# A change to a kernel

A Trainium2 kernel in Tile. Each change is traced through the code before it is run; then its result is given, and at the end why.

## The inputs

From the reference program:

~~~python
D_MODEL = 2048
BATCH = 1
SEQ = 256
DEPTH = 1
PLE_DIM = 256
D_FF = 5632
RET_HEADS = 8
RET_DK = 128
RET_DV = 256
RET_CHUNK = 128
RET_THETA = 10000.0
ATT_HEADS = 16
ATT_KV_HEADS = 4
ATT_DH = 64
WINDOW = 128
ATT_BLOCK = 128
ROPE_THETA = 500000.0
ROPE_DIMS = ATT_DH // 4
LN_EPS = 1e-5
GN_EPS = 1e-5
RET_QK = RET_HEADS * RET_DK
RET_V = RET_HEADS * RET_DV
ATT_Q = ATT_HEADS * ATT_DH
ATT_KV = ATT_KV_HEADS * ATT_DH
IN_SIZES = (RET_QK, RET_QK, RET_V, RET_V, ATT_Q, ATT_KV, ATT_KV, D_MODEL, D_MODEL)
D_IN = sum(IN_SIZES)
SPLIT_POINTS = tuple(int(v) for v in np.cumsum(IN_SIZES)[:-1])
kernel_name = "hybrid_retention_swa_sink_macaron_deepnorm"
_drawn_inputs = setup_inputs
def setup_inputs(seed: int = 0) -> dict:
    key = jax.random.key(seed)
    ks = jax.random.split(key, 20)
    f32 = jnp.float32
    beta = (8.0 * DEPTH) ** -0.25
    def nrm(k, shape, scale):
        return jax.random.normal(k, shape, f32) * scale
    x = jax.random.normal(ks[0], (BATCH, SEQ, D_MODEL), f32)
    p = jax.random.normal(ks[1], (DEPTH, BATCH, SEQ, PLE_DIM), f32)
    offset = jax.random.randint(ks[2], (BATCH, 1), 0, 4096, dtype=jnp.int32)
    positions = offset + jnp.arange(SEQ, dtype=jnp.int32)[None, :]
    ln_g = 1.0 + nrm(ks[3], (DEPTH, 4, D_MODEL), 0.02)
    ln_b = nrm(ks[4], (DEPTH, 4, D_MODEL), 0.02)
    w_ffn1_gu = nrm(ks[5], (DEPTH, D_MODEL, 2 * D_FF), D_MODEL ** -0.5)
    w_ffn1_down = nrm(ks[6], (DEPTH, D_FF, D_MODEL), beta * D_FF ** -0.5)
    w_in = nrm(ks[7], (DEPTH, D_MODEL, D_IN), D_MODEL ** -0.5)
    ret_gn_g = 1.0 + nrm(ks[8], (DEPTH, RET_V), 0.02)
    att_sinks = nrm(ks[9], (DEPTH, ATT_HEADS), 1.0)
    w_ret_out = nrm(ks[10], (DEPTH, RET_V, D_MODEL), RET_V ** -0.5)
    w_att_out = nrm(ks[11], (DEPTH, ATT_Q, D_MODEL), ATT_Q ** -0.5)
    w_mix_out = nrm(ks[12], (DEPTH, D_MODEL, D_MODEL), beta * D_MODEL ** -0.5)
    w_ffn2_gu = nrm(ks[13], (DEPTH, D_MODEL, 2 * D_FF), D_MODEL ** -0.5)
    w_ffn2_down = nrm(ks[14], (DEPTH, D_FF, D_MODEL), beta * D_FF ** -0.5)
    w_ple_gate = nrm(ks[15], (DEPTH, D_MODEL, D_MODEL), D_MODEL ** -0.5)
    w_ple_proj = nrm(ks[16], (DEPTH, PLE_DIM, D_MODEL), beta * PLE_DIM ** -0.5)
    return {"x": x, "p": p, "positions": positions, "ln_g": ln_g, "ln_b": ln_b,
            "w_ffn1_gu": w_ffn1_gu, "w_ffn1_down": w_ffn1_down, "w_in": w_in,
            "ret_gn_g": ret_gn_g, "att_sinks": att_sinks, "w_ret_out": w_ret_out,
            "w_att_out": w_att_out, "w_mix_out": w_mix_out, "w_ffn2_gu": w_ffn2_gu,
            "w_ffn2_down": w_ffn2_down, "w_ple_gate": w_ple_gate, "w_ple_proj": w_ple_proj}
def setup_inputs(seed=0):
    import zlib
    import numpy as np
    out = dict(_drawn_inputs(seed))
    spreads = {}
    factors = {}
    for name, (base, spread) in spreads.items():
        noise = np.random.default_rng([zlib.crc32(name.encode()), seed]).standard_normal(out[name].shape)
        drawn = base * np.exp(spread * noise) if base else spread * noise
        out[name] = __import__('jax').numpy.asarray(drawn.astype(out[name].dtype))
    for name, factor in factors.items():
        out[name] = (out[name] * factor).astype(out[name].dtype)
    return out
~~~

## The kernel

This version passes the check below. Parts that the changes do not touch are left out, as marked.

~~~python
from contextlib import ExitStack
import concourse.bass as bass
import concourse.tile as tile
from concourse import mybir
from concourse._compat import with_exitstack
from concourse.masks import make_identity
F32 = mybir.dt.float32
F32R = mybir.dt.float32r
I32 = mybir.dt.int32
AF = mybir.ActivationFunctionType
ALU = mybir.AluOpType
PSUM = bass.MemoryType.PSUM
P = 128
S = 256
D = 2048
FF = 5632
HR, DK, DV = 8, 128, 256
HA, HKV, DH = 16, 4, 64
WINDOW = 128
ALPHA = 2.0**0.25
LN_EPS = 1e-5
GN_EPS = 1e-5
KD = D // P
KF = FF // P
HELD_MIX = 4
FRONT = 6
WARM = 19
BUSY = 12, 2
FRONT_PAIRS = 3
# ... lines 30 to 35 stand in the diff
BIG = 3.0e38
MAGIC = 12582912.0
INV_2PI = 0.15915494309189535
TWO_PI = (6.283203125, -1.7814338207244873e-05, -3.4824552130885422e-09, 2.489120021209601e-13)
@with_exitstack
def layer(ctx: ExitStack, tc: tile.TileContext, io):
    nc = tc.nc
    sync, act, dve, pool, pe = nc.sync, nc.scalar, nc.vector, nc.gpsimd, nc.tensor
    const = ctx.enter_context(tc.tile_pool(name="const", bufs=1))
    big = ctx.enter_context(tc.tile_pool(name="big", bufs=1))
    slots = ctx.enter_context(tc.tile_pool(name="slots", bufs=SLOTS))
    small = ctx.enter_context(tc.tile_pool(name="small", bufs=3))
    dram = ctx.enter_context(tc.tile_pool(name="dram", bufs=1, space=bass.MemoryType.DRAM))
    psum = ctx.enter_context(tc.tile_pool(name="psum", bufs=8, space=PSUM))
    def bank(name):
        return psum.tile([P, 512], F32, tag="ps", name=name)
    def banks(name):
        return [bank(name + str(j)) for j in range(2)]
    def slot(shape, dt, name):
        return slots.tile(shape, dt, tag="slot", name=name)
    def half(name):
        return slot([P, 2, 256], F32, name)
    plan = []
    def chunk_of(key):
        name, at = key[0], key[1:]
        if name.endswith("_gu"):
            j, gu, c = at
            w = io[name][2 * j : 2 * j + 2, gu, c // 2, :, c % 2 * 2 : c % 2 * 2 + 2, :]
            return w.rearrange("g p k n -> p g (k n)")
        if name[-1] == "2":
            j, c = at
            w = io[name[:-1]][j : j + 2, c // 2, :, c % 2 * 2 : c % 2 * 2 + 2, :]
            return w.rearrange("g p k n -> p g (k n)")
        return io[name][at]
    def split(dst_hi, dst_lo, src, lo_engine=None):
        act.copy(dst_hi, src)
        (lo_engine or dve).tensor_tensor(dst_lo, src, dst_hi, ALU.subtract)
    class Chunk:
        def __init__(self, key, pieces=1, queue=None):
            src = chunk_of(key)
            self.key, self.paired = key, key[0].endswith("_gu") or key[0][-1] == "2"
            self.name = "_".join(map(str, key))
            self.raw = slot(list(src.shape), F32, "r" + self.name)
            n = src.shape[2] // pieces
            self.parts = [slice(j * n, j * n + n) for j in range(pieces)]
            for at in self.parts:
                (queue or sync).dma_start(self.raw[:, :, at], src[:, :, at])
        def make_hi(self):
            self.hi, self.lo = (slot(list(self.raw.shape), F32R, w + self.name) for w in "hl")
        def make_part(self, at):
            split(self.hi[:, :, at], self.lo[:, :, at], self.raw[:, :, at])
        def make(self):
            self.make_hi()
            split(self.hi, self.lo, self.raw)
        def of(self, v, kk):
            if self.paired:
                return v.rearrange("p g (k n) -> p g k n", k=2)[:, :, kk, :]
            return v[:, kk, :]
        def columns(self, kk):
            return self.of(self.hi, kk), self.of(self.lo, kk)
    class Single:
        loads, makes, keeps, time = 1, 2, 2, 12
        def __init__(self, key):
            self.key = key
        def load(self, **how):
            self.chunk = Chunk(self.key, **how)
        def make(self):
            self.chunk.make()
    class Seven:
        loads, makes, keeps, time = 2, 6, 7, 21
        def __init__(self, key, other):
            self.key, self.other = key, other
        def load(self):
            self.a, self.b = Chunk(self.key), Chunk(self.other)
        def make(self):
            a, b = self.a, self.b
            nm = a.name
            b11, b21, b12, b22 = a.of(a.raw, 0), a.of(a.raw, 1), b.of(b.raw, 0), b.of(b.raw, 1)
            u, v = (slot([P, 2, 512], F32, w + nm) for w in "uv")
            def shaped(x):
# ... lines 116 to 134 left out
        loads, makes, keeps, time = 6, 3, 7, 21
# ... lines 136 to 192 left out
    def fill(must=False):
        while True:
# ... lines 195 to 203 left out
            first = loaded[0] if loaded else plan[0] if plan else None
            queued += sum(u.time for u in loaded)
            if plan and queued < room["far"] and plan[0].loads + first.makes <= left:
# ... lines 207 to 228 left out
        room.update(slots=n, ahead=ahead, far=far)
# ... lines 230 to 270 left out
    def features_out(groups, n_k, rhs, before=None):
# ... lines 272 to 276 left out
    class Sum:
        def __init__(self, ap, n):
            self.ap, self.n, self.left = ap, n, n
        def add(self, left, right):
# ... lines 281 to 284 left out
            first = self.left == self.n
            self.left -= 1
            pe.matmul(o, al, bh, start=first, stop=False)
# ... lines 288 to 295 left out
    def tokens_out(key, n_k, lhs, ps, n=512, before=None):
# ... lines 297 to 309 left out
    def block(name, units, keys, lhs, forms, sums, fold, before=None):
        sevens = [p for kind, p in units if kind != "P"]
        if sevens:
            p1, p6, p7, q5 = (Sum(bank(f"{name}s{j}"), len(sevens)) for j in range(4))
        for j, (kind, p) in enumerate(units):
# ... lines 315 to 332 left out
            if p == sevens[-1]:
# ... lines 334 to 338 left out
            if p == sevens[-1]:
# ... lines 340 to 360 left out
    def units_of(order, sevens, ahead=()):
        sevens, ahead = list(sevens), list(ahead)
        plain = [p for p in range(KD // 2) if p not in sevens + ahead]
        of = {"S": sevens, "D": ahead, "P": plain}
        return [(kind, of[kind].pop(0)) for kind in order]
# ... lines 366 to 383 left out
    def paired_out(key, n_k, lhs, ps, before=None):
# ... lines 385 to 473 left out
        at = slice(k0 % 8 * P, (k0 % 8 + nk) * P)
# ... lines 475 to 477 left out
        at = slice(k0 % 8 * P, (k0 % 8 + nk) * P)
# ... lines 479 to 483 left out
        ps = bank(f"lnps{i}{t}{k0}").rearrange("p (a b) -> p a b", a=4)[:, :nk]
# ... lines 485 to 493 left out
    class Norm:
# ... lines 495 to 518 left out
        def more(self, t, c):
            ln_normal(self.y, t, *self.mvr[t], *self.vectors, 4 * c, 4)
        def turn(self, t, c):
            args = self.y, t, self.i, self.new
            if c < 3 and (t, c + 1) != self.put_off:
                self.more(t, c + 1)
# ... lines 525 to 530 left out
        def follow(self, n, events):
            while events and events[0][0] == n:
# ... lines 533 to 537 left out
                elif what == "more":
                    self.more(*self.put_off)
# ... lines 540 to 564 left out
        def first(self, steps, lhs, sums, events):
# ... lines 566 to 595 left out
            raw, pt = p_raws.pop(), slot([P, 2, 512], F32R, "pt")
            split(pt[:, :, :S], pt[:, :, S:], raw)
            p_parts.append(pt)
    def put_by(blks, between):
        pt = p_parts.pop()
        lhs = lambda k: (pt[:, k, :S], pt[:, k, S:])
        done_blks = []
        for j, blk in enumerate(blks):
            u = take(("w_pp", blk, 0))
            ps = banks(f"pp{blk}")
            sums = [Sum(b, 2) for b in ps]
            for t in range(2):
                tokens_chunk(u.chunk, 0, lhs, sums, (t,))
                if t:
                    done(u)
                between(2 * j + t + 1)
            done_blks.append((blk, ps))
        for blk, ps in done_blks:
            v = slot([P, 2, 512], F32, f"pps{blk}")
            for t in range(2):
                act.copy(v[:, t], ps[t])
            pp[blk] = dram.tile([P, 2, 512], F32, name=f"ppd{blk}")
            sync.dma_start(pp[blk], v)
    ident = const.tile([P, P], F32, name="ident")
    make_identity(nc, ident)
    cst = const.tile([P, 6], F32, name="cst")
    newton = cst[:, 4:6]
    mask = const.tile([P, 384], F32, name="mask")
    gn = const.tile([P, KD], F32, name="gn")
    sink = const.tile([P, HA], F32, name="sink")
    trig = {}
    few = const.tile([P, 3], F32, name="few")
    warm = few[:, 0:1]
    roots = {LN_EPS: few[:, 1:2], 4 * LN_EPS: few[:, 2:3]}
    ht = big.tile([P, KD, 512], F32R, tag="ht", name="xt")
    def load_constants():
        act.dma_start(cst, io["cst"])
        act.dma_start(mask, io["mask"])
        act.dma_start(gn, io["gn"])
        act.dma_start(sink, io["att_sinks"].broadcast_to([P, HA]))
    x_columns = [
        io["x"][0, :, c * 512 : (c + 1) * 512].rearrange("(t p) n -> p t n", t=2) for c in range(4)
    ]
    rows = {i: [dram.tile([P, 2, 512], F32, name=f"y{i}{c}") for c in range(4)] for i in range(2)}
    def rotary_table(nm):
        inv, sgn = (0, 2) if nm == "r" else (1, 3)
        pos_i = slot([P, S], I32, "pos_i" + nm)
        act.dma_start(pos_i, io["positions"].broadcast_to([P, S]))
        pos = slot([P, S], F32, "pos" + nm)
        yield
        dve.tensor_copy(pos, pos_i)
        table = slot([P, 2, S], F32, "trig" + nm)
        cos, sin = trig[nm] = table[:, 0, :], table[:, 1, :]
        w = slot([P, 4, S], F32, "rot" + nm)
        ang, n, na, nb = (w[:, j, :] for j in range(4))
        dve.tensor_scalar(ang, pos, cst[:, inv : inv + 1], None, ALU.mult)
        dve.tensor_scalar(n, ang, INV_2PI, MAGIC, ALU.mult, ALU.add)
        dve.tensor_scalar(n, n, MAGIC, None, ALU.subtract)
        dve.tensor_scalar(na, n, 1.0 / 2048.0, MAGIC, ALU.mult, ALU.add)
        dve.tensor_scalar(na, na, MAGIC, 2048.0, ALU.subtract, ALU.mult)
        dve.tensor_tensor(nb, n, na, ALU.subtract)
        yield
        for who, j in ((na, 0), (nb, 0), (na, 1), (nb, 1), (na, 2), (nb, 2), (na, 3)):
            dve.scalar_tensor_tensor(ang, who, -TWO_PI[j], ang, ALU.mult, ALU.add)
            if who is nb:
                yield
        yield
        dve.tensor_scalar(n, ang, 3.1415925, -3.1415925, ALU.min, ALU.max)
        yield
        act.activation(nb, n, AF.Sin)
        yield
        dve.tensor_scalar(sin, nb, cst[:, sgn : sgn + 1], None, ALU.mult)
        dve.tensor_scalar(na, ang, 1.5707963267948966, None, ALU.add)
        dve.tensor_scalar(n, na, 3.141592653589793, -6.283185307179586, ALU.is_gt, ALU.mult)
        dve.tensor_tensor(na, na, n, ALU.add)
        dve.tensor_scalar(na, na, 3.1415925, -3.1415925, ALU.min, ALU.max)
        yield
        act.activation(cos, na, AF.Sin)
        yield
    def gu_units(name, j):
# ... lines 676 to 690 stand in the diff
        )
        while sevens or plain:
            for kind, of in (("S", sevens), ("P", plain)):
                if of:
                    first.append((kind, of.pop(0)))
        plain = [p for p in range(KF // 2) if p // 2 not in SEVEN_DOWN]
        second = [("P", p) for p in plain[:2]]
        rest = plain[2:]
        for g in SEVEN_DOWN:
            for e in range(2):
                second += [("S", 2 * g + e), ("P", rest.pop(0))]
        return first, second + [("P", p) for p in rest[:-n_held]], rest[-n_held:]
    def down_keys(name, b):
        return lambda n, p: (name + "_down", 2 * b + n, p)
# ... lines 705 to 711 stand in the diff
    def ffn(name, i, ht, norm, keep, residual, keepers, away):
        if i == 0:
            slots_for_weights(9)
        rhs = lambda k: (ht[:, k, :S], ht[:, k, S:])
        raws = []
        made = {}
        def forms(p):
            return made[p // 2](p % 2)
        def turned(j, v):
            raw = slot([P, 4, S], F32, f"{name}a{j}")
            raws.append(raw)
            ps = banks(f"{name}t{j}")
            for k in range(4):
                for t in range(2):
                    at = slice(k % 2 * S + t * P, k % 2 * S + t * P + P)
                    pe.transpose(ps[k // 2][:, at], v[:, t, k * P : (k + 1) * P], ident)
            for h in range(2):
                act.copy(raw[:, 2 * h : 2 * h + 2], ps[h].rearrange("p (b n) -> p b n", b=2))
        acts = {}
        def convert(g):
            hi, lo = (slot([P, 4, S], F32R, f"{name}a{w}{g}") for w in "hl")
            split(hi, lo, raws[g])
            acts[g] = hi, lo
        for j in range(KF // 4):
            pg, pu = banks(f"{name}g{j}"), banks(f"{name}u{j}")
            units = gu_units(name, j)
            n_of = {(0, 0): KD, (0, 1): KD, (1, 0): KD, (1, 1): KD}
            for kind, p in units:
                if kind != "P":
                    for at in ((0, 0), (0, 1), (1, 0)):
                        n_of[at] -= 1
                    n_of[1, 1] -= 2
            sums = [[Sum((pg, pu)[n][t], n_of[t, n]) for n in range(2)] for t in range(2)]
            got = []
            if norm is not None and j == 0:
                front, units = units[:FRONT_PAIRS], units[FRONT_PAIRS:]
                steps = [(gu_keys(name, 0)(n, p), 2 * p, n) for _, p in front for n in range(2)]
                norm.first(steps, rhs, sums, (
                    (3, (1, 0)), (5, "more"), (5, (1, 1)), (7, (0, 2)), (8, (1, 2)), (9, (0, 3)), (10, (1, 3)), (10, "go"),
                ))
                slots_for_weights(24)
            def before(u, j=j, offset=KD // 2 - len(units)):
                u += offset
                if j == 0 and norm is None and u % 2 == 0:
                    first_chunk(u // 2)
                    if u == 6:
                        slots_for_weights(24)
                    if u == 2:
                        load_constants()
                if j == 0 and u == 7:
                    for g in sorted({p // 2 for p in SEVEN}):
                        hi, lo = (slot([P, 8, P], F32R, f"{name}f{w}{g}") for w in "hl")
                        made[g] = seven_forms(keep[g], hi, lo)
                    if name == "f2":
                        g = AHEAD[1][0] // 2
                        made[g] = forms_of([ht[:, 4 * g : 4 * g + 4, :]], f"{name}f{g}")
                if name == "f2" and j in AHEAD and u == 0:
                    slots_for_weights(AHEAD_SLOTS - j)
                if j == KF // 4 - 1 and u in (4, 6):
                    convert(u // 2 - 2)
            block(f"{name}{j}", units, gu_keys(name, j), rhs, forms, sums, lambda *a: got.extend(seven_common(*a)), before)
            if got:
                g, v = got
                for x, ps in ((g, pg), (v, pu)):
                    for t in range(2):
                        dve.tensor_tensor(x[:, t], x[:, t], ps[t], ALU.add)
                act.activation(g, g, AF.Silu)
                dve.tensor_tensor(v, g, v, ALU.mult)
            else:
                v = slot([P, 2, 512], F32, f"{name}v{j}")
                for t in range(2):
                    act.activation(v[:, t], pg[t], AF.Silu)
                for t in range(2):
                    dve.tensor_tensor(v[:, t], v[:, t], pu[t], ALU.mult)
            later(2, lambda j=j, v=v: turned(j, v))
        stats = small.tile([P, 2, 4, 6], F32, tag="stats", name=name + "st", bufs=1)
        def others(n, ahead=45):
            slots_for_weights(SLOTS - 4 - n - (2 if lazy else 0), ahead, max(90, ahead + 12))
        lhs = lambda k: tuple(a[:, k % 4, :] for a in acts[k // 4])
# ... lines 791 to 797 stand in the diff
            n_of[b] = {(t, n): KF - (2 * s if t and n else s) for t in range(2) for n in range(2)}
        def fold(b):
            def f(*a):
                e, w = seven_common(*a)
                for x, v in ((y[2 * b], e), (y[2 * b + 1], w)):
                    dve.scalar_tensor_tensor(x, x, 2.0 * ALPHA, v, ALU.mult, ALU.add)
            return f
        def before_unit(u):
            if u == 0 and name == "f1":
                lazy.append(rotary_table("r"))
            g = u // 2 + 2
            others(2 * KF // 4 - max(0, KF // 4 - 1 - g) + (2 if u >= 10 else 0))
            if u % 2 == 0:
                if 2 <= u < 2 + 2 * len(SEVEN_DOWN):
                    at = u // 2 - 1
                    made[SEVEN_DOWN[at]] = seven_forms(raws[SEVEN_DOWN[at]], space[:, 2 * at], space[:, 2 * at + 1])
                if g < KF // 4:
                    convert(g)
            if u in (11, 12):
                y[u - 11] = load_columns(residual, u - 11, name + "y")
        pn = [banks(f"{name}d{n}") for n in range(2)]
        sums = [[Sum(pn[n][t], n_of[0][t, n]) for n in range(2)] for t in range(2)]
        block(f"{name}d0", first, down_keys(name, 0), lhs, forms, sums, fold(0), before_unit)
        for n in range(2):
            for t in range(2):
                dve.tensor_tensor(y[n][:, t], y[n][:, t], pn[n][t], ALU.add)
        for n in range(2):
            block_stats(stats, y, n)
        last_ahead = 136
        last = {}
        for at, (kind, p) in enumerate(second + [("P", p) for p in held]):
            last[p // 2] = at
        def before_unit(u):
            others(2 * sum(at >= u for at in last.values()) + (4 if u < 12 else 9), 45 if u < len(second) - 5 else last_ahead)
            if u in (11, 12):
                y[u - 9] = load_columns(residual, u - 9, name + "y")
            if u == 13:
                load_for_norm(i)
            if u == len(second) - 1:
                make_for_norm()
                quiet(i < 2)
        pt_ = [banks(f"{name}e{t}") for t in range(2)]
        sums = [[Sum(pt_[t][n], n_of[1][t, n]) for n in range(2)] for t in range(2)]
        block(f"{name}d1", second, down_keys(name, 1), lhs, forms, sums, fold(1), before_unit)
        slots_for_weights(27, last_ahead, last_ahead + 24)
        steps = [(down_keys(name, 1)(n, p), 2 * p, n) for n in range(2) for p in held]
        def combine(sl, p):
            dve.tensor_tensor(sl, sl, p, ALU.add)
        norm = Norm((2, 3), sums, combine, y, stats, i, 4 * LN_EPS, keepers, away, (0, 3))
        if i < 2:
            events = ((8, (0, 0)), (10, (0, 1)), (11, (0, 2)), (12, "make"), (12, "make"), (12, "sums"))
            norm.run(steps, lhs, events, (0, 1), 4)
        else:
            norm.run(steps, lhs, ((9, (0, 0)), (11, (0, 1))))
        return norm
    def joined(ps, name, dst=None):
        lo = half(name + "lo")
        v = half(name + "v") if dst is None else dst
        for f in range(2):
            act.copy(lo[:, f], ps[f][:, S:])
            dve.tensor_tensor(v[:, f], ps[f][:, :S], lo[:, f], ALU.add)
        return v
    def rotate(ps, name, dst, cos, sin, shuffle):
        q = joined(ps, name)
        qs = half(name + "sh")
        dve.stream_shuffle(qs, q, shuffle)
        c, s = (v[:, None, :].broadcast_to([P, 2, S]) for v in (cos, sin))
        dve.tensor_tensor(q, q, c, ALU.mult)
        dve.tensor_tensor(qs, qs, s, ALU.mult)
        dve.tensor_tensor(dst, q, qs, ALU.add)
    SH_R = [(i + 16) % 32 for i in range(32)]
    SH_A = [i + 8 if i < 8 else i - 8 if i < 16 else i for i in range(32)]
    GATE_UNITS = units_of("PPSSPSSP", (0, 1, 2, 3))
    RET_UNITS = units_of("PPPSPSPP", (0, 1))
    gate_keys = lambda b: lambda n, p: ("w_in_f2", 29 + 4 * b + 2 * n, p)
    ret_keys = lambda b: lambda n, p: ("w_ret2", 4 * b + 2 * n, p)
    def plan_mixers():
        plan_tokens(("w_rv", 0), KD)
        for grp in range(8):
            plan_features([("w_in_f", grp)], KD)
# ... lines 878 to 899 left out
    def mixers(ht, norm, residual, keepers, away):
# ... lines 901 to 914 left out
        ps = banks("rv0")
        sums = [[Sum(ps[t], KD)] for t in range(2)]
        norm.first([(("w_rv", 0, c), 2 * c, 0) for c in range(FRONT)], rhs, sums, (
            (5, (1, 0)), (6, (1, 1)), (8, (1, 2)), (8, "more"), (9, (1, 3)), (10, (0, 3)), (10, "go"),
# ... lines 919 to 926 left out
        ahead = [(gu_keys("f2", j)(0, p), gu_keys("f2", j)(1, p)) for j in AHEAD for p in AHEAD[j]]
# ... lines 928 to 1046 left out
        ps = banks("av")
# ... lines 1048 to 1140 left out
        at = [[] for _ in range(40)]
# ... lines 1142 to 1223 left out
        ps = banks("mo3")
        sums = [[Sum(ps[t], KD)] for t in range(2)]
        make_for_norm()
        first = KD // 2 - HELD_MIX
        slots_for_weights(26, 136, 160)
        for c in range(first):
# ... lines 1230 to 1233 left out
        steps = [(("w_mix", 3, c), 2 * c, 0) for c in range(first, KD // 2)]
# ... lines 1235 to 1237 left out
    def embedding(ht, norm, y):
        stats = small.tile([P, 2, 4, 6], F32, tag="stats", name="plst", bufs=1)
        def finish(blk, ps, sg, t, pieces=1):
# ... lines 1241 to 1312 left out
        for blk in range(4):
# ... lines 1314 to 1317 left out
            if blk == 0:
# ... lines 1319 to 1321 left out
                norm.first(steps, lhs, [[s] for s in sums], (
                    (1, (0, 2)), (1, "sums"), (5, (1, 0)), (6, (1, 1)), (7, (1, 2)), (7, "more"), (8, (1, 3)),
# ... lines 1324 to 1365 left out
    def load_x_chunk(c):
# ... lines 1367 to 1373 left out
        for at in parts:
# ... lines 1375 to 1381 left out
        first, second = (u.chunk for u in ready)
        split_x(c, parts[0])
        first.make_part(first.parts[0])
        split_x(c, parts[1])
        first.make_part(first.parts[1])
        for at in second.parts:
            second.make_part(at)
# ... lines 1389 to 1393 left out
        ps = bank("warm")
        for _ in range(WARM):
            pe.transpose(ps[:, :P], ident, ident)
    with tc.manual_schedule():
# ... lines 1398 to 1401 left out
        plan_ffn("f1")
# ... lines 1403 to 1405 left out
        plan_ffn("f2")
        for blk in range(4):
            plan_tokens(("w_pg", blk), KD)
        kept = sorted({p // 2 for p in SEVEN})
        warm_up()
        norm = ffn("f1", 0, ht, None, x_parts, x_columns, (), rows[0])
        norm = mixers(norm.new, norm, rows[0], kept, rows[1])
        norm = ffn("f2", 2, norm.new, norm, norm.keep, rows[1], (), None)
        embedding(norm.new, norm, norm.y)
        assert not (plan or loaded or ready or side or lazy) and not room["used"]
def kernel(**inputs):
# ... lines 1417 to 1438 left out
    order = lane // 32 * 16 + lane % 16 + 64 * half_of
    rq, rk = (w.reshape(D, HR, DK)[:, :, order].reshape(D, HR * DK) for w in (rq, rk))
# ... lines 1441 to 1500 left out
~~~

## The check

Each version is built for the chip and then run in the instruction-level simulator with its race detector on. The run must end, and the outputs must be finite and agree with the reference within bounds. A version can fail by a data race, a semaphore race, a deadlock, NaN or inf, wrong values, a read of memory that it has not written, or a refusal by the build. The simulator fills memory that was never written with NaN and refuses most reads of bytes that still belong to an earlier tile. Tile gives a tile its slot at its first write; tiles of one tag take their slots in the order in which the code first writes them, while other ready work may be reordered; a deadlock over slots is found when the kernel is built. The race detector takes semaphore waits and drains, with what follows from them, as order. Queue order serves between TensorE's matmuls and transposes, except in the row-tile case below; on another engine it does not order a compute instruction's write after an earlier compute instruction's read, whatever the distance. It also counts as data races, when nothing orders them, two engines on one PSUM bank and 32-partition quadrant, reads included; two matmuls from different row tiles of one tiling mode into one bank and quadrant; and two Pool instructions in which different Q7 cores both read or both write the same 16 partitions, the cores being counted from each operand's start partition. A wait on an engine's compute instruction covers its earlier compute instructions. Most reads of SBUF or PSUM bytes last written under another tensor's name are refused, padding included.

## Change 1, to the kernel above

~~~diff
--- before.py
+++ after.py
@@ -30,6 +30,7 @@
 HELD_PAIRS = 2, 3
 SLOTS = 46
 SEVEN = (0, 1, 2, 3)
+MORE = {"f1": (3, 7), "f2": (9,)}
 AHEAD = {1: (4, 5), 2: (4,), 3: (4, 5), 4: (4,), 5: (4, 5), 7: (4, 5)}
 AHEAD_SLOTS = 32
 SEVEN_DOWN = (6, 7, 8, 9)
@@ -676,15 +677,18 @@
         if j == 0:
             return [("P", p) for p in range(KD // 2)]
         if name == "f2" and j in AHEAD:
-            return units_of(*(("PPSDSDSP", SEVEN[:3]) if j % 2 else ("PPSSDSSP", SEVEN)), AHEAD[j])
-        order = "PPSSPSSP" if j % 2 == 0 else "PPSPSPSP"
+            order = ("PSDSSDSP" if j in MORE[name] else "PPSDSDSP") if j % 2 else "PPSSDSSP"
+            return units_of(order, SEVEN[: order.count("S")], AHEAD[j])
+        order = "PPSSPSSP" if j % 2 == 0 or j in MORE[name] else "PPSPSPSP"
         return units_of(order, SEVEN[: order.count("S")])
     def gu_keys(name, j):
         return lambda n, p: (name + "_gu", j, n, p)
-    def down_units(n_held):
+    def down_units(n_held, more):
         first = [("P", p) for p in range(2 * SEVEN_DOWN[0])]
         g = SEVEN_DOWN[0]
         sevens = [2 * h for h in SEVEN_DOWN[:3]] + [2 * SEVEN_DOWN[2] + 1, 2 * SEVEN_DOWN[3]]
+        if more:
+            sevens.append(2 * SEVEN_DOWN[3] + 1)
         plain = [p for p in range(2 * g, KF // 2) if p not in sevens]
         plain = [p for p in plain if p < 2 * SEVEN_DOWN[2]] + sorted(
             (p for p in plain if p >= 2 * SEVEN_DOWN[2]), key=lambda p: p < 2 * SEVEN_DOWN[3] + 2
@@ -705,7 +709,7 @@
     def plan_ffn(name):
         for j in range(KF // 4):
             block_units(gu_units(name, j), gu_keys(name, j))
-        first, second, held = down_units(HELD_PAIRS[name == "f2"])
+        first, second, held = down_units(HELD_PAIRS[name == "f2"], name == "f1")
         block_units(first, down_keys(name, 0))
         block_units(second, down_keys(name, 1))
         plan.extend(Single(down_keys(name, 1)(n, p)) for n in range(2) for p in held)
@@ -791,7 +795,7 @@
         y = {}
         space = big.tile([P, 2 * len(SEVEN_DOWN), 8, P], F32R, tag="ht", name=name + "forms")
         made = {}
-        first, second, held = down_units(HELD_PAIRS[name == "f2"])
+        first, second, held = down_units(HELD_PAIRS[name == "f2"], name == "f1")
         n_of = {}
         for b, units in enumerate((first, second + [("P", p) for p in held])):
             s = sum(kind == "S" for kind, p in units)
~~~

### Trace

1. Hunks in diff order.
   - `MORE` is a new dictionary: `"f1": (3, 7)` and `"f2": (9,)`.
   - `gu_units`: the order strings change for some odd blocks `j`. This touches the unit kinds, the weight plan, the four extra banks of a seven block and the `slot` tag.
   - `down_units(n_held, more)`: pair 19 (`2 * SEVEN_DOWN[3] + 1`) joins the sevens of `first` when `more` is set.
   - `plan_ffn` and `ffn`: both pass `name == "f1"` as `more`.

2. `gu_units`, f1, by hand. KF // 4 = 11, so `j` runs 0..10, and KD // 2 = 8 pairs.
   - j=0 returns eight P, as before.
   - j=1 is odd and not in (3, 7): "PPSPSPSP", three S, so SEVEN[:3] = (0,1,2) and five plain pairs 3..7. The string has five P.
   - j=3: "PPSSPSSP" has four S and four P. `units_of` gets sevens (0,1,2,3) and plain [4,5,6,7], and every pop succeeds.
   - j=7 is the same, and j=10 is even and unchanged.
   
   No list runs short, and all eight pairs appear once.

3. `gu_units`, f2.
   - j in AHEAD is 1,2,3,4,5,7, and `MORE["f2"]` holds only 9. "PSDSSDSP" is therefore never selected.
   - Odd ones get "PPSDSDSP" with count 3, hence SEVEN[:3], as before, with two D from (4,5).
   - j=2 and j=4 get "PPSSDSSP": four S, one D, three P against pairs 5,6,7.
   - j=9 is not in AHEAD and gets "PPSSPSSP" with four S and four plain.
   
   The names passed are "f1" and "f2", so `MORE[name]` has no missing key. j=9 alone changes in f2.

4. Does pair 3 at j=3, 7 and 9 have its forms? `made` is filled at `if j == 0 and u == 7` for `{p // 2 for p in SEVEN}` = {0, 1}. `forms(3)` is `made[1](1)`, which the even blocks j=2 and onward already call. The bytes are written in block 0, before any of the new uses. The question closes at that loop.

5. Do the accumulation counts follow? `n_of` starts at KD = 16 and is reduced per non-P unit by 1 for three outputs and by 2 for `(1, 1)`. At j=3 that gives 12, 12, 12 and 8. Even blocks with the same string use the same numbers. The extra sums take `len(sevens)` = 4. A seven thus leaves one add in three outputs and none in (1,1), consistent with `n_of`. The start flag is `self.left == self.n`, taken on the first addition. The first unit in these blocks is P, which reaches all four outputs.

6. `down_units` for f1. KF // 2 = 22.
   - `first` begins with P0..P11.
   - Sevens before: [12, 14, 16, 17, 18]; after: [12, 14, 16, 17, 18, 19].
   - Plain before: [13,15] + [20,21,19], where 19 sorts last because `p < 20` is true. After: [13,15,20,21].
   - The `while sevens or plain` loop gives S12 P13 S14 P15 S16 P20 S17 P21 S18 S19. The guard `if of:` handles the empty plain list on the last two trips.
   
   The total is 12 + 10 = 22 units, each pair once. `second` is built from `SEVEN_DOWN` and `n_held`, without `more`, and does not change.

7. Sums of block d0. s = 6, so `n_of[0]` is 44 - 6 = 38 for three outputs and 44 - 12 = 32 for (1,1). By hand: 16 P units give 32 to every output, and 6 S units give one more to three outputs, which is 38, 38, 38 and 32. The last add to (1,1) is now at P21 and the other three end at S19. Each `Sum` counts its own `left`, so the different ends do no harm. s for block d1 is 8 as before.

8. Is a form for pair 19 written in time? `before_unit` makes `made[SEVEN_DOWN[at]]` at u = 2, 4, 6, 8 for groups 6, 7, 8, 9, from `raws`, into `space[:, 2 * at]` and `space[:, 2 * at + 1]`. Group 9 is made at u=8 and S19 is unit 21. `made[9](1)` is also what block d1 calls for its own S19 in the unchanged code. The new read is of written bytes.

9. What does the lost P19 leave behind? `acts[9]` is still produced by `convert(9)` at u=14 (g = 7 + 2). The `others` count still reserves two slots for group 9. No tile is read unwritten by this.

10. The block now ends in S, which no earlier block did: gate and gu orders end in P. Could the fold be lost or late? The printed `if p == sevens[-1]` stands in `block` twice, and its bodies are left out. `sevens[-1]` is 19, met at the last trip of the enumeration. Callers need the fold complete on return, since `if got:` tests it directly after `block`. The condition itself does not mention a following unit. Whether a hidden body postpones something to the next trip is not shown.

11. Operands of the fold: `fold(0)` reads `y[0]` and `y[1]`, loaded by `if u in (11, 12)`, well before unit 21. After the block, `y[n][:, t] + pn[n][t]` follows the fold in program order. Both write the same `y` tile on `dve`, and Tile orders that by its access history.

12. PSUM banks: `pn` takes four and p1, p6, p7, q5 take four, total 8 of `bufs=8`. Block d1 first writes `pt_` at its first P. In the traced order the fold and the four `pn` additions come before that write, so the banks' releases depend only on earlier work. The later fold may delay d1's start, but it makes no cycle. The transposes of `turned(10)` come from `later(2, ...)`; their raws must exist by `convert(10)` at u=16, and nothing moves in units 0..11.

13. Slots. At u=21, `others(2*11 - 0 + 2)` gives 46 - 4 - 24 = 18, or 16 while `lazy` holds something. S18 kept is 7, and S19 during its making needs 2 + 6 = 8: together 15, within 16. Is the room otherwise respected? The fill line tests `plan[0].loads + first.makes <= left`, so the plan waits rather than overcommits. The fold's outputs fall in the reserve of 4, as they did after S18. At d1's u=0 the room is 46 - 4 - 26 = 16, so the boundary is not looser than before. For the new gu blocks, two S in a row is the pattern of every even block.

14. Plan against use: `plan_ffn` and `ffn` call the same `gu_units` and `down_units` with equal arguments, so the keys that are taken match the order planned, and the closing assertion on an empty plan is not disturbed.

15. Precision: the seven-product form is already applied to 8 pairs in d1 and 4 per even gu block. Three more gu units and one down unit enlarge the same rounding slightly; nothing printed makes a new order of error.

16. Weighing. No printed line yields a race, an unwritten read, a wrong count or a shape error. The riskiest new point is the final S19 in d0 with its fold at the end of the block; `if p == sevens[-1]` and the caller's immediate `if got:` close it as far as the printed lines go. Next is slot room at the SS end, closed by the 15 of 16 count. The forecast is a pass, with residual doubt over the omitted body of `block` and the fill loop.

Verdict before the run: it passes the check (chance of passing: 80 in 100).

### Result

The version passed the check.

## Why change 1 passed

A near version deadlocked:

~~~text
DeadlockException: Deadlock detected!
Tile f2t20_14296 (needed by I-14298, InstMatmult from kernel.py::731) is waiting for a slot of tag 'ps' of pool 'psum' (bufs=8); all of that tag's slots are held by f23s0_14197, f23s1_14198, f23s2_14199, f23s3_14200, f2g30_14193, f2g31_14194, f2u30_14195, f2u31_14196.
If the tiles on a line above must be live at the same time, raise bufs= for their tag or give some of them another tag.
  line 1501, in kernel: with tile.TileContext(nc) as tc:
~~~

From that version to this one:

~~~diff
--- before.py
+++ after.py
@@ -31,5 +31,5 @@
 SLOTS = 46
 SEVEN = (0, 1, 2, 3)
-MORE = {"f1": (3, 7), "f2": (3, 7, 9)}
+MORE = {"f1": (3, 7), "f2": (9,)}
 AHEAD = {1: (4, 5), 2: (4,), 3: (4, 5), 4: (4,), 5: (4, 5), 7: (4, 5)}
 AHEAD_SLOTS = 32
~~~

The place that could break is the start of a gu block with sevens. Such a block holds `pg`, `pu` (four banks) and four more for `p1, p6, p7, q5`, which is all eight of `bufs=8`. The previous block's `turned` needs two banks as well, and it is deferred by `later(2, ...)`. Two leading P units leave four banks free while it runs.

The near version lists 3 under `MORE["f2"]`, so f2 block 3 takes "PSDSSDSP" and its first seven comes second. The message shows the result. `f23s0` to `f23s3`, with `f2g30`, `f2g31`, `f2u30` and `f2u31`, hold every slot, and `f2t20`, the transposes of block 2, waits. `pg` and `pu` are read only after `block` returns, and the four sums are read no earlier than the last seven, as `if p == sevens[-1]:` suggests. None of the eight has been freed when the transposes need their banks. The message reports the eight-slot limit and names the eight holders. The body of `later` is left out, so the exact unit at which the transposes run is not printed.

Here `"f2": (9,)` keeps "PSDSSDSP" unselected: blocks 3 and 7 take "PPSDSDSP", and f2 block 9 and f1 blocks 3 and 7 take "PPSSPSSP". All begin with PP.

On a chip. No chip run of this version is shown, and a pass in the simulator leaves that open.

The trace in hindsight. The forecast was right. Step 3 decided it by showing that "PSDSSDSP" is never selected, but it drew nothing from the leading letters. Step 12 adds up to eight banks for the d0 block only, and never adds the two of `turned` to a gu block's eight.

Step 16 is false in "the caller's immediate `if got:`", and step 10 leans on the same test: d0 passes `fold(0)` and its caller goes straight to the `pn` additions. Step 13's "every even block" and step 15's "4 per even gu block" are false for j=0, which is eight P. Steps 10 and 13 rested on left-out parts of `block` and `fill`. The pass settles the doubts over the final S19 and slot room in the simulator.

To carry over. When a unit order is changed in a block whose sums fill all eight PSUM slots, count also the banks of work deferred from the block before, and check that enough plain units still precede the first seven.
